# A change to a kernel

A Trainium2 kernel in Tile for eight cores. Each change is traced through the code before it is run; then its result is given, and at the end why.

## The inputs

From the reference program:

~~~python
D_MODEL = 1024
BATCH = 1
SEQ = 1024
DEPTH = 1
CTX_LEN = 256
GRID_W = 64
POOL_WIDTH = D_MODEL
POOL_GROUPS = 4
POOL_GROUP_DIM = POOL_WIDTH // POOL_GROUPS
POOL_WINDOWS = (2, 4, 8, 16)
N_HEADS = 16
QK_NOPE = 128
QK_ROPE = 64
V_DIM = 128
Q_LORA = 256
KV_LORA = 128
MLA_WIDTH = N_HEADS * V_DIM
ROPE_THETA = 10000.0
Q_BLOCK = 128
NORM_EPS = 1e-6
IN_SPLITS = (POOL_WIDTH, POOL_WIDTH, Q_LORA, KV_LORA + QK_ROPE, MLA_WIDTH, D_MODEL, D_MODEL)
IN_WIDTH = sum(IN_SPLITS)
kernel_name = "hybrid_pool_mla_prefix_dit_block"
_drawn_inputs = setup_float32
def setup_float32(seed: int = 0) -> dict:
    key = jax.random.key(0)
    ks = jax.random.split(key, 20)
    f32 = jnp.float32
    n = lambda k, shape, s: jax.random.normal(k, shape, f32) * s
    return {
        "x": n(ks[0], (BATCH, SEQ, D_MODEL), 1.0),
        "c": n(ks[1], (BATCH, D_MODEL), 1.0),
        "ctx": n(ks[2], (BATCH, CTX_LEN, D_MODEL), 1.0),
        "c_ctx": n(ks[3], (D_MODEL,), 1.0),
        "ada_w": n(ks[4], (DEPTH, D_MODEL, 3 * D_MODEL), D_MODEL ** -0.5),
        "ada_b": n(ks[5], (DEPTH, 3 * D_MODEL), 0.02),
        "norm_g": 1.0 + n(ks[6], (DEPTH, D_MODEL), 0.05),
        "w_in": n(ks[7], (DEPTH, D_MODEL, IN_WIDTH), D_MODEL ** -0.5),
        "b_gate": n(ks[8], (DEPTH, 2 * D_MODEL), 0.02),
        "w_pool": n(ks[9], (DEPTH, POOL_GROUPS, POOL_GROUP_DIM, POOL_GROUP_DIM), POOL_GROUP_DIM ** -0.5),
        "pool_scale": 1.0 + n(ks[10], (DEPTH, POOL_WIDTH), 0.1),
        "q_norm_g": 1.0 + n(ks[11], (DEPTH, Q_LORA), 0.05),
        "w_qb": n(ks[12], (DEPTH, Q_LORA, N_HEADS * (QK_NOPE + QK_ROPE)), Q_LORA ** -0.5),
        "kv_norm_g": 1.0 + n(ks[13], (DEPTH, KV_LORA), 0.05),
        "w_kvb": n(ks[14], (DEPTH, KV_LORA, N_HEADS * (QK_NOPE + V_DIM)), KV_LORA ** -0.5),
        "w_proj_pool": n(ks[15], (DEPTH, POOL_WIDTH, D_MODEL), POOL_WIDTH ** -0.5),
        "w_proj_mla": n(ks[16], (DEPTH, MLA_WIDTH, D_MODEL), MLA_WIDTH ** -0.5),
        "w_out": n(ks[17], (DEPTH, D_MODEL, D_MODEL), D_MODEL ** -0.5),
        "final_g": 1.0 + n(ks[18], (D_MODEL,), 0.05),
    }
def setup_float32(seed=0):
    import zlib
    import numpy as np
    out = dict(_drawn_inputs(seed))
    spreads = {}
    factors = {'ctx': 8.0,
     'ada_b': 4.093,
     'norm_g': 2.679,
     'b_gate': 8.0,
     'q_norm_g': 8.0,
     'kv_norm_g': 8.0}
    for name, (base, spread) in spreads.items():
        noise = np.random.default_rng([zlib.crc32(name.encode()), seed]).standard_normal(out[name].shape)
        drawn = base * np.exp(spread * noise) if base else spread * noise
        out[name] = __import__('jax').numpy.asarray(drawn.astype(out[name].dtype))
    for name, factor in factors.items():
        out[name] = (out[name] * factor).astype(out[name].dtype)
    return out
def setup_inputs():
    return {k: jnp.asarray(v).astype(jnp.bfloat16) for k, v in setup_float32(0).items()}
~~~

## The kernel

This version passes the check below. Parts that the changes do not touch are left out, as marked.

~~~python
import contextlib
import numpy as np
from concourse import mybir
import concourse.bass as bass
from concourse.libnrt import PhysicalAddress
from concourse.masks import make_identity
from concourse.replica_groups import get_dma_mask_from_physical, logical_to_physical_core_id
F32 = mybir.dt.float32
BF = mybir.dt.bfloat16
F16 = mybir.dt.float16
AF = mybir.ActivationFunctionType
ALU = mybir.AluOpType
AX = mybir.AxisListType
GROUPS = [list(range(8))]
SYNC = (mybir.DependencyClass.Sync, mybir.DependencyReason.DATA)
def input_shard_spec():
    cores = ("core_a", "core_b", "hbm")
    return {
        "ctx": (None, cores, None),
        "ada_w": (None, None, cores),
        "ada_b": (None, cores),
    }
def _tables():
    grid_w, half = 64, 32
    t_row = np.repeat(np.arange(16, dtype=np.float32), grid_w)
    t_col = np.tile(np.arange(grid_w, dtype=np.float32), 16)
# ... lines 27 to 31 left out
    tab = np.zeros((8, 128, 1040), np.float16)
# ... lines 33 to 55 left out
def kernel(tc, ins, outs):
    with contextlib.ExitStack() as es:
        E = mybir.EngineType
        es.enter_context(tc.manual_schedule(engines={E.PE, E.DVE, E.Activation, E.SP, E.Pool}))
        _body(tc, ins, outs, es)
def _body(tc, ins, outs, es):
# ... lines 62 to 68 left out
    at = es.enter_context(tc.sbuf_pool(name="at", bufs=2))
    a1 = es.enter_context(tc.sbuf_pool(name="a1", bufs=1))
    psr = es.enter_context(tc.psum_pool(name="psr", bufs=1))
    es0 = contextlib.ExitStack()
    ps0 = es0.enter_context(tc.psum_pool(name="ps0", bufs=5))
    def s_tile(shape, dt, name):
        return ps0.tile(shape, dt, name=name, tag="s")
    vec = sb.tile([16, 128], BF, name="vec")
    vec1 = sb.tile([11, 128], BF, name="vec1")
    vec2 = sb.tile([11, 128], BF, name="vec2")
    def rows(ap):
        return ap.rearrange("(k p) -> k p", p=128)
    nc.sync.dma_start(out=vec[0:8, :], in_=rows(ins["c"][0]))
    nc.scalar.dma_start(out=vec[8:16, :], in_=rows(ins["c_ctx"]))
    ada = wp.tile([128, 8, 384], BF, name="ada", tag="wch")
# ... lines 84 to 86 left out
    xh = sb.tile([48, 1024], BF, name="xh")
    nc.scalar.dma_start(out=xh[0:32, :], in_=ins["ctx"][0])
    pid = nc.sync.partition_id()
    xo = sb.tile([128, 1024], BF, name="xo")
# ... lines 91 to 94 left out
    wqkv = wp.tile([128, 8, 448], BF, name="wqkv", tag="wch")
    nc.sync.dma_start(out=wqkv[:, 0:4, :], in_=w_in[:, 0:4, 2048:2496])
    idb = sb.tile([128, 128], BF, name="idb")
    make_identity(nc, idb[:])
    mhalf = sb.tile([128, 4], F32, name="mhalf")
    nc.gpsimd.memset(mhalf[:], -0.5)
    warm = sb.tile([128, 1], F32, name="warm")
# ... lines 102 to 104 left out
    idh = sb.tile([128, 128], F16, name="idh")
    nc.vector.tensor_copy(idh[:], idb[:])
    st = sb.tile([128, 8], F32, name="st")
    nc.vector.memset(st[:], 1.0)
    s3 = sb.tile([128, 4], F32, name="s3")
    nc.vector.memset(s3[:], 1.0)
    ones_b = sb.tile([128, 128], BF, name="ones_b")
    nc.vector.memset(ones_b[:], 1.0)
    ones_h = sb.tile([128, 128], F16, name="ones_h")
# ... lines 114 to 117 left out
    qrp = sb.tile([128, 16, 128], F16, name="qrp")
    cka = sb.tile([128, 10, 129], F16, name="cka")
    nc.gpsimd.memset(qrp[:], 0.0)
    nc.gpsimd.memset(cka[:, :, 128:129], 1.0)
    def dummies(n):
        pdm = psr.tile([128, 384], F32, name="pdm", tag="f")
        for _ in range(n):
            nc.tensor.matmul(pdm[:], lhsT=ones_b[:], rhs=ada[:, 0, :], start=True, stop=True, skip_group_check=True)
    pv = s_tile([128, 16], BF, "pv")
    nc.tensor.transpose(pv[:], vec[:], idb[0:16, 0:16])
    vc = sb.tile([128, 16], F32, name="vc")
    nc.vector.tensor_copy(vc[:], pv[:])
    th = sb.tile([128, 16], F32, name="th")
    nc.scalar.activation(th[:], vc[:], AF.Tanh, scale=0.5)
    nc.vector.tensor_scalar(th[:], th[:], 0.5, 0.5, ALU.mult, ALU.add)
    sc = sb.tile([128, 2, 8], F16, name="sc")
# ... lines 134 to 136 left out
    vc1 = sb.tile([128, 11], F32, name="vc1")
# ... lines 138 to 144 left out
    adm = sb.tile([128, 3, 2], F32, name="adm")
# ... lines 146 to 148 left out
    vc2 = sb.tile([128, 11], F32, name="vc2")
    ps_half = sb.tile([128, 8], F32, name="ps_half")
    dummies(7)
    junk = sb.tile([128, 1024], BF, name="junk")
    junk2 = sb.tile([48, 1024], BF, name="junk2")
    nc.scalar.activation(junk[:], xo[:], AF.Square, scale=1.0 / 32, accum_out=st[:, 0:1])
    adg = sb.tile([128, 8, 6], F32, name="adg")
# ... lines 156 to 165 left out
    dgx = sb.tile([128, 128], F16, name="dgx")
    nc.vector.tensor_scalar(dgx[:], idh[:], st[:, 2:3], None, ALU.mult)
    dgh = sb.tile([48, 48], F16, name="dgh")
# ... lines 169 to 172 left out
    for ks in ((0, 1, 2), (3, 4, 5, 6), (7,)):
        t = s_tile([128, len(ks), 128], F32, "pxo") if len(ks) > 1 else psr.tile([128, 1, 128], F32, name="pxo7", tag="sm")
# ... lines 175 to 180 left out
    def held(dma, src):
        tc.add_manual_dep(dma.ins, src.ins.name, mybir.DependencyInfo(*SYNC), reason="exchange goes first")
    held(nc.sync.dma_start(out=wqkv[:, 4:8, :], in_=w_in[:, 4:8, 2048:2496]), adm_i)
    tab = sb.tile([128, 1040], F16, name="tab")
    nc.sync.dma_start(out=tab[:], in_=d_tab[bass.ds(pid, 1)].rearrange("r p t -> (r p) t"))
    wqbt, wkvt = [], []
    for g in range(4):
        t = sb.tile([128, 2, 768], BF, name=f"wqb{g}")
        wqbt.append(t)
        t = sb.tile([128, 1024], BF, name=f"wkv{g}")
        wkvt.append(t)
    def load_g(g):
        d1 = nc.sync.dma_start(out=wqbt[g][:], in_=w_qb[:, :, g * 768:(g + 1) * 768])
        d2 = nc.sync.dma_start(out=wkvt[g][:], in_=ins["w_kvb"][0][:, g * 1024:(g + 1) * 1024])
        return [d1, d2]
    load_g(0)
    load_g(1)
    W = {}
    def load_w(nm, col, k0, dst=None, after=None, ah=0):
        t = dst if dst is not None else wp.tile([128, 8, 512], BF, name="wch", tag="wch")
        src = ins[nm][0].rearrange("(k p) c -> p k c", p=128)[:, k0:k0 + 8, col:col + 512]
        for hh in range(2):
            d = nc.sync.dma_start(out=t[:, hh * 4:(hh + 1) * 4, :], in_=src[:, hh * 4:(hh + 1) * 4, :])
            if after is not None and hh == ah:
                held(d, after)
        W[(nm, col, k0)] = t
    qan = sb.tile([128, 256], F16, name="qan")
    qaT = sb.tile([128, 2, 128], F16, name="qaT")
    qnT = sb.tile([128, 16, 128], F16, name="qnT", tag="A")
    qtT = sb.tile([128, 16, 128], F16, name="qtT")
    wkT = sb.tile([128, 16, 128], BF, name="wkT", tag="G")
    wqr = sb.tile([128, 2, 16, 64], BF, name="wqr", tag="B")
    qraw = sb.tile([128, 8, 128], F16, name="qraw", tag="D")
    rtmp = sb.tile([128, 8, 128], F16, name="rtmp", tag="E")
    ctmp = sb.tile([128, 8, 128], F16, name="ctmp", tag="F")
    bg = sb.tile([16, 128], BF, name="bg")
    bgT = sb.tile([128, 16], F32, name="bgT")
    fg = sb.tile([1, 1024], BF, name="fg")
    rot_t = tab[:, 384:512]
    def q0(g):
        hs = slice(g * 4, g * 4 + 4)
        for k in range(2):
            nc.gpsimd.tensor_copy(wqr[:, k, hs], wqbt[g][:, k, :].rearrange("p (h c) -> p h c", c=192)[:, :, 128:192])
    def qA(g, alloc, copy):
        pw = alloc([128, 4, 128], BF, "pw")
        for j in range(4):
            nc.tensor.transpose(pw[:, j, :], wkvt[g][:, j * 256:j * 256 + 128], idb[:])
        copy(wkT[:, g * 4:g * 4 + 4, :], pw[:])
    def qB(g, alloc, copy):
        pn = alloc([128, 4, 128], F32, "pn")
        for j in range(4):
            for k in range(2):
                nc.tensor.matmul(pn[:, j, :], lhsT=wqbt[g][:, k, j * 192:j * 192 + 128], rhs=qaT[:, k, :],
                                 start=(k == 0), stop=(k == 1))
        copy(qnT[:, g * 4:g * 4 + 4, :], pn[:])
    def qC(g, alloc):
        pr = alloc([128, 2, 128], F32, "pr")
        for j in range(2):
            for k in range(2):
                nc.tensor.matmul(pr[:, j, :], lhsT=wqr[:, k, g * 4 + 2 * j:g * 4 + 2 * j + 2, :].rearrange("p a c -> p (a c)"),
                                 rhs=qaT[:, k, :], start=(k == 0), stop=(k == 1))
        nc.scalar.copy(qraw[:, g * 2:g * 2 + 2, :], pr[:])
    def qD(g, alloc):
        pt = alloc([128, 4, 128], F32, "pt")
        for j in range(4):
            h = g * 4 + j
            nc.tensor.matmul(pt[:, j, :], lhsT=wkT[:, h, :], rhs=qnT[:, h, :], start=True, stop=True)
        nc.scalar.copy(qtT[:, g * 4:g * 4 + 4, :], pt[:])
    def qE_mm(g, alloc):
        gs = slice(g * 2, g * 2 + 2)
        prr = alloc([128, 2, 128], F32, "prr")
        nc.tensor.matmul(prr[:], lhsT=rot_t, rhs=qraw[:, gs, :], start=True, stop=True)
        return prr
    def qE_ev(g, prr, eng):
        gs = slice(g * 2, g * 2 + 2)
        cosb = tab[:, 128:256].unsqueeze(1).to_broadcast([128, 2, 128])
        sinb = tab[:, 256:384].unsqueeze(1).to_broadcast([128, 2, 128])
        eng.tensor_tensor(ctmp[:, gs, :], qraw[:, gs, :], cosb, ALU.mult)
        nc.vector.tensor_tensor(rtmp[:, gs, :], prr[:], sinb, ALU.mult)
        qv = qrp[:].rearrange("p (a two) t -> p a two t", two=2)
        eng.tensor_tensor(qv[0:64, gs, 0, :], ctmp[0:64, gs, :], rtmp[0:64, gs, :], ALU.add)
        eng.tensor_tensor(qv[64:128, gs, 1, :], ctmp[64:128, gs, :], rtmp[64:128, gs, :], ALU.add)
    def qE(g, alloc, eng):
        qE_ev(g, qE_mm(g, alloc), eng)
    kall = sb.tile([128, 8, 320], F16, name="kall")
    with tc.collective(replica_groups=GROUPS, shared_outs=[kall[:]], sems=1) as cc:
        AB = sb.tile([128, 2, 8, 2], F32, name="AB")
        nc.vector.scalar_tensor_tensor(AB[:, 0], av[:, 8:16, :], 1.0,
                                       vc1[:, 0:8].unsqueeze(2).to_broadcast([128, 8, 2]), ALU.add, ALU.mult)
        nc.vector.tensor_copy(AB[:, 1], av[:, 0:8, :])
        hx = sb.tile([128, 8, 176], F16, name="hx")
        for k in range(3):
            nc.vector.tensor_scalar(hx[:, k, 8:136], pxo[k], AB[:, 0, k, 0:1], AB[:, 1, k, 0:1], ALU.mult, ALU.add)
        for k in range(3, 8):
            nc.scalar.activation(hx[:, k, 8:136], pxo[k], AF.Identity, bias=AB[:, 1, k, 0:1], scale=AB[:, 0, k, 0:1])
        tmpc = sb.tile([128, 8, 48], F32, name="tmpc")
        nc.vector.tensor_tensor(tmpc[:, :, 0:32], pxh[:, :, 0:32], AB[:, 0, :, 1:2].to_broadcast([128, 8, 32]), ALU.mult)
        nc.vector.tensor_tensor(hx[:, :, 144:176], tmpc[:, :, 0:32], AB[:, 1, :, 1:2].to_broadcast([128, 8, 32]), ALU.add)
        pq = s_tile([128, 192], F32, "pq")
        for n, k in enumerate((0, 3, 1, 4, 2, 5, 6, 7)):
            nc.tensor.matmul(pq[:], lhsT=hx[:, k, 8:136], rhs=wqkv[:, k, 256:448], start=(n == 0), stop=(n == 7))
        pc = s_tile([32, 192], F32, "pc")
# ... lines 283 to 287 left out
        pay = sb.tile([128, 256], F16, name="pay")
        payc = sb.tile([32, 256], F16, name="payc")
        krr = sb.tile([128, 64], F32, name="krr")
        r3 = sb.tile([128, 3], F32, name="r3")
        nc.scalar.activation(junk[:, 0:128], pq[:, 0:128], AF.Square, scale=128 ** -0.5, accum_out=s3[:, 0:1])
        nc.vector.tensor_copy(krr[:], pq[:, 128:192])
        t1 = sb.tile([128, 64], F32, name="t1")
        t2 = sb.tile([128, 64], F32, name="t2")
        kv4 = krr[:].rearrange("p (s h j) -> p s h j", s=2, h=2)
        sn4 = tab[:, 64:128].rearrange("p (s h j) -> p s h j", s=2, h=2)
        t24 = t2[:].rearrange("p (s h j) -> p s h j", s=2, h=2)
        nc.vector.tensor_tensor(t1[:], krr[:], tab[:, 0:64], ALU.mult)
        nc.vector.tensor_scalar(s3[:, 0:1], s3[:, 0:1], 1e-6, None, ALU.add)
        nc.gpsimd.tensor_tensor(r3[:, 0:1], s3[:, 0:1], mhalf[:, 0:1], ALU.pow)
        nc.vector.tensor_tensor(t24[:, :, 0, :], kv4[:, :, 1, :], sn4[:, :, 0, :], ALU.mult)
        nc.vector.tensor_tensor(t24[:, :, 1, :], kv4[:, :, 0, :], sn4[:, :, 1, :], ALU.mult)
        nc.vector.tensor_tensor(pay[:, 128:192], t1[:], t2[:], ALU.add)
        nc.vector.tensor_copy(pay[:, 0:128], pq[:, 0:128])
        nc.scalar.activation(junk[0:32, 0:128], pc[:, 0:128], AF.Square, scale=128 ** -0.5, accum_out=s3[0:32, 1:2])
        nc.vector.tensor_scalar(s3[:, 1:2], s3[:, 1:2], 1e-6, None, ALU.add)
        nc.gpsimd.tensor_tensor(r3[:, 1:2], s3[:, 1:2], mhalf[:, 0:1], ALU.pow)
        nc.vector.tensor_copy(pay[:, 192:256], pay[:, 128:192])
        nc.scalar.copy(payc[:, 0:192], pc[:])
        nc.scalar.copy(payc[:, 192:256], payc[:, 128:192])
        nc.scalar.activation(junk[:, 0:256], pqq[:], AF.Square, scale=1.0 / 16, accum_out=s3[:, 2:3])
        dgk = sb.tile([128, 128], F16, name="dgk")
        nc.vector.tensor_scalar(dgk[:], idh[:], r3[:, 0:1], None, ALU.mult)
        nc.vector.tensor_scalar(s3[:, 2:3], s3[:, 2:3], 1e-6, None, ALU.add)
        nc.gpsimd.tensor_tensor(r3[:, 2:3], s3[:, 2:3], mhalf[:, 0:1], ALU.pow)
        dgc = sb.tile([32, 32], F16, name="dgc")
        nc.vector.tensor_scalar(dgc[:], idh[0:32, 0:32], r3[0:32, 1:2], None, ALU.mult)
        ppr = s_tile([128, 160], F32, "ppr")
        ppt = s_tile([128, 160], F32, "ppt")
# ... lines 321 to 324 left out
        mine = sb.tile([128, 2, 160], F16, name="mine")
# ... lines 326 to 334 left out
        dgq = sb.tile([128, 128], F16, name="dgq")
# ... lines 336 to 340 left out
        for j in range(2):
            nc.vector.tensor_scalar(qaT[:, j, :], pqa[:, j, :], vc2[:, j:j + 1], None, ALU.mult)
        qA(1, s_tile, nc.vector.tensor_copy)
        qB(0, s_tile, nc.scalar.copy)
        qC(0, s_tile)
        qB(1, s_tile, nc.vector.tensor_copy)
# ... lines 347 to 349 left out
        qD(1, s_tile)
        qE(1, s_tile, nc.gpsimd)
        cc.wait_inc(cc.sems[0], inc, acquire=[kall[:]])
    mb = tab[:, 1024:1040].unsqueeze(1).to_broadcast([128, 8, 16])
    nc.vector.tensor_tensor(tmpc[:, :, 32:48], pxh[:, :, 32:48], AB[:, 0, :, 0:1].to_broadcast([128, 8, 16]), ALU.mult)
    nc.gpsimd.tensor_tensor(tmpc[:, :, 32:48], tmpc[:, :, 32:48], AB[:, 1, :, 0:1].to_broadcast([128, 8, 16]), ALU.add)
    nc.gpsimd.tensor_tensor(hx[:, :, 0:8], tmpc[:, :, 32:40], mb[:, :, 0:8], ALU.mult)
    nc.gpsimd.tensor_tensor(hx[:, :, 136:144], tmpc[:, :, 40:48], mb[:, :, 8:16], ALU.mult)
    load_w("w_in", 2496, 0, after=mine_i, ah=1)
    load_g(2)
# ... lines 360 to 365 left out
    wpool = sb.tile([128, 4, 2, 256], BF, name="wpool")
    nc.sync.dma_start(out=wpool[:], in_=ins["w_pool"][0].rearrange("g (k p) d -> p g k d", p=128))
    load_w("w_in", 1536, 0)
    wo = [sb.tile([128, 8, 512], BF, name=f"wo{i}") for i in range(2)]
# ... lines 370 to 379 left out
    kcx = sb.tile([128, 2, 2, 128], F16, name="kcx")
    kal4 = kall[:].rearrange("p r (a t) -> p a r t", a=2)
    for a in range(2):
        nc.scalar.copy(kcx[:, a].rearrange("p b t -> p (b t)").rearrange("p (r t) -> p r t", t=32),
                       kal4[:, a, :, 128:160])
    def key(a, kt):
        return kall[:, kt, a * 160:a * 160 + 128] if kt < 8 else kcx[:, a, kt - 8, :]
    es0.close()
    psS = es.enter_context(tc.psum_pool(name="psS", bufs=1, reuse_waits="tile"))
    S = psS.tile([128, 2, 10, 128], F32, name="S")
    Sbank = S[:].rearrange("p a k q -> p (a k q)")
    zT = sb.tile([128, 16, 128], BF, name="zT")
    gm2 = sb.tile([128, 16, 128], BF, name="gm2")
    gp2 = sb.tile([128, 8, 128], BF, name="gp2")
    H = {}
    def scores(h):
        for kt in (range(10) if h % 2 == 0 else (2, 3, 4, 5, 6, 7, 8, 9, 0, 1)):
            shared = (kt >= 8) if h % 2 == 0 else (kt < 2)
            for a, q in enumerate((qtT, qrp)):
                m = nc.tensor.matmul(S[:, h % 2, kt, :], lhsT=key(a, kt), rhs=q[:, h, :], start=(a == 0), stop=(a == 1), skip_group_check=True)
                if h and not shared:
                    for d in (H[h - 1]["dmax"], H[h - 1]["dsub"]):
                        tc.declare_no_dep(m.ins, d.ins, reason="other banks")
    def d_max(h):
        mx = at.tile([128, 128], BF, name="mx", tag="mx")
        d = nc.vector.tensor_reduce(mx[:], S[:, h % 2].rearrange("p k q -> p q k"), axis=AX.X, op=ALU.max)
        H[h] = dict(mx=mx, dmax=d)
        return d
    def p_maxT(h):
        pm = psr.tile([128, 128], BF, name="pm", tag="sm")
        nc.tensor.transpose(pm[:], H[h]["mx"][:], idb[:])
        H[h]["pm"] = pm
    def d_maxT(h):
        pm = H[h]["pm"]
        nm = at.tile([128, 1], F32, name="nm", tag="nm")
        nc.vector.reduce_max(nm[:], pm[:], axis=AX.X)
        D = at.tile([128, 128], BF, name="D", tag="D")
        nc.vector.tensor_scalar(D[:], idb[:], nm[:], None, ALU.mult)
        H[h]["D"] = D
    def p_bcast(h):
        pb = psr.tile([128, 128], F32, name="pb", tag="sm")
        nc.tensor.matmul(pb[:], lhsT=ones_b[:], rhs=H[h]["D"][:], start=True, stop=True)
        mbc = at.tile([128, 128], F32, name="mbc", tag="mbc")
        nc.scalar.copy(mbc[:], pb[:])
        H[h]["mbc"] = mbc
    def d_sub(h):
        sx = at.tile([128, 10, 128], F32, name="sx", tag="sx")
        H[h]["dsub"] = nc.vector.tensor_tensor(sx[:], S[:, h % 2], H[h]["mbc"][:].unsqueeze(1).to_broadcast([128, 10, 128]), ALU.subtract)
        H[h]["sx"] = sx
        return H[h]["dsub"]
    def a_exp(h):
        P = at.tile([128, 10, 128], BF, name="P", tag="P")
        nc.scalar.activation(P[:], H[h]["sx"][:], AF.Exp, scale=192 ** -0.5)
        H[h]["P"] = P
    def p_pv(h):
        po = psr.tile([128, 129], F32, name="po", tag="po")
        for kt in range(10):
            nc.tensor.matmul(po[:], lhsT=H[h]["P"][:, kt, :], rhs=cka[:, kt, :], start=(kt == 0), stop=(kt == 9))
        H[h]["po"] = po
    def d_rcp(h):
        ri = at.tile([128, 1], F32, name="ri", tag="ri")
        nc.vector.reciprocal(ri[:], H[h]["po"][:, 128:129])
        H[h]["ri"] = ri
    def a_oc(h):
        ri = H[h]["ri"]
        oc = at.tile([128, 128], F16, name="oc", tag="oc")
        nc.scalar.activation(oc[:], H[h]["po"][:, 0:128], AF.Copy, scale=ri[:])
        H[h]["oc"] = oc
    def p_oT(h):
        poT = psr.tile([128, 128], F16, name="poT", tag="sm")
        nc.tensor.transpose(poT[:], H[h]["oc"][:], idh[:])
        H[h]["poT"] = poT
    def a_oT(h):
        poT = H[h]["poT"]
        ocT = at.tile([128, 128], F16, name="ocT", tag="ocT")
        nc.scalar.copy(ocT[:], poT[:])
        H[h]["ocT"] = ocT
    def p_wv(h):
        pz = psr.tile([128, 128], F32, name="pz", tag="sm")
        g, j = h // 4, h % 4
        nc.tensor.matmul(pz[:], lhsT=wkvt[g][:, j * 256 + 128:j * 256 + 256], rhs=H[h]["ocT"][:], start=True, stop=True)
        H[h]["pz"] = pz
    def d_z(h):
        nc.vector.scalar_tensor_tensor(zT[:, h, :], H[h]["pz"][:], 0.5, gm2[:, h, :], ALU.mult, ALU.mult)
    def f_alloc(shape, dt, name):
        return psr.tile(shape, dt, name=name, tag="f")
    def f_gate(dst, base, g):
        w = W[("w_in", base, 0)]
        box = {}
        def mm(j, k):
            def go():
                if not box:
                    box["p"] = f_alloc([128, 4, 128], F32, "pg")
                nc.tensor.matmul(box["p"][:, j, :], lhsT=w[:, k, j * 128:(j + 1) * 128], rhs=hx[:, k, 8:136],
                                 start=(k == 0), stop=(k == 7))
            return go
        def evac():
            tg = at.tile([128, 4, 128], F16, name="tg", tag="tg")
            xg = at.tile([128, 4, 128], F16, name="xg", tag="xg")
            nc.scalar.activation(tg[:], box["p"][:], AF.Tanh, scale=0.5)
            nc.scalar.copy(xg[:], box["p"][:])
            nc.gpsimd.tensor_tensor(tg[:], tg[:], xg[:], ALU.mult)
            nc.gpsimd.tensor_tensor(dst[:, g * 4:(g + 1) * 4, :], tg[:], xg[:], ALU.add)
        return [mm(j, k) for j in range(4) for k in range(8)], evac
    uT = sb.tile([128, 8, 144], F32, name="uT")
    dT = sb.tile([128, 8, 128], F16, name="dT")
    zpT = sb.tile([128, 8, 128], BF, name="zpT")
    def pool_part(g):
        src = uT[:, 2 * g:2 * g + 2, :]
        width = 144
        for lv in range(g + 1):
            step = 1 << lv
            dst = a1.tile([128, 2, 144], F32, name=f"pl{lv % 2}", tag=f"pl{lv % 2}")
            width -= step
            nc.gpsimd.tensor_tensor(dst[:, :, 0:width], src[:, :, 0:width], src[:, :, step:step + width], ALU.add)
            src = dst
        o = 8 - (1 << g)
        m = a1.tile([128, 2, 128], F32, name="plm", tag="plm")
        cb = tab[:, 512 + g * 128:640 + g * 128].unsqueeze(1).to_broadcast([128, 2, 128])
        nc.gpsimd.tensor_tensor(m[:], src[:, :, o:o + 128], cb, ALU.mult)
        nc.gpsimd.tensor_tensor(dT[:, 2 * g:2 * g + 2, :], m[:], uT[:, 2 * g:2 * g + 2, 8:136], ALU.subtract)
    def f_u(tiles):
        box = {}
        def mm(n, ct, k):
            def go():
                if not box:
                    box["p"] = f_alloc([128, len(tiles), 144], F32, "pu")
                w = W[("w_in", 512 * (ct // 4), 0)]
                c0 = (ct % 4) * 128
                nc.tensor.matmul(box["p"][:, n, :], lhsT=w[:, k, c0:c0 + 128], rhs=hx[:, k, 0:144],
                                 start=(k == 0), stop=(k == 7))
            return go
        def evac():
            nc.scalar.copy(uT[:, tiles[0]:tiles[-1] + 1, :], box["p"][:])
            for g in range(4):
                if 2 * g + 1 in tiles:
                    pool_part(g)
        return [mm(n, ct, k) for n, ct in enumerate(tiles) for k in range(8)], evac
    def f_pool(hf):
        box = {}
        def mm(j, k):
            def go():
                if not box:
                    box["p"] = psr.tile([128, 4, 128], F32, name="pp", tag="po")
                g, e = (hf * 4 + j) // 2, j % 2
                nc.tensor.matmul(box["p"][:, j, :], lhsT=wpool[:, g, k, e * 128:(e + 1) * 128], rhs=dT[:, 2 * g + k, :],
                                 start=(k == 0), stop=(k == 1))
            return go
        def evac():
            for j in range(4):
                ct = hf * 4 + j
                nc.vector.scalar_tensor_tensor(zpT[:, ct, :], box["p"][:, j, :], ps_half[:, ct:ct + 1], gp2[:, ct, :], ALU.mult, ALU.mult)
        return [mm(j, k) for j in range(4) for k in range(2)], evac
    late = {}
    def lazy(name, shape, dt, tag):
        if name not in late:
            late[name] = sb.tile(shape, dt, name=name, tag=tag)
        return late[name]
    def f_m(i):
        w = W[("w_in", 4544 + 512 * i, 0)]
        box = {}
        def mm(j, k):
            def go():
                if not box:
                    box["p"] = f_alloc([128, 4, 128], F32, "pmg")
                nc.tensor.matmul(box["p"][:, j, :], lhsT=w[:, k, j * 128:(j + 1) * 128], rhs=hx[:, k, 8:136], start=(k == 0), stop=(k == 7))
            return go
        def evac():
            thm = lazy("thm", [128, 4, 512], F16, "A")
            for j in range(4):
                nc.scalar.activation(thm[:, i, j * 128:(j + 1) * 128], box["p"][:, j, :], AF.Tanh, scale=0.5, bias=bgT[:, i * 4 + j:i * 4 + j + 1])
        return [mm(j, k) for j in range(4) for k in range(8)], evac
    def f_pp(i):
        w = W[("w_proj_pool", 512 * i, 0)]
        box = {}
        def mm(j, k):
            def go():
                if not box:
                    box["p"] = f_alloc([128, 4, 128], F32, "py")
                nc.tensor.matmul(box["p"][:, j, :], lhsT=w[:, k, j * 128:(j + 1) * 128], rhs=zpT[:, k, :], start=(k == 0), stop=(k == 7))
            return go
        def evac():
            mgp = lazy("mgp", [128, 2, 512], BF, "B")
            nc.vector.scalar_tensor_tensor(mgp[:, i, :], late["thm"][:, i, :], 1.0, box["p"][:].rearrange("p a t -> p (a t)"), ALU.add, ALU.mult)
        return [mm(j, k) for j in range(4) for k in range(8)], evac
    gbc = sb.tile([128, 1024], F32, name="gbc")
    fgb = sb.tile([128, 1024], BF, name="fgb")
    Dgs = []
    for hf in range(2):
        Dg = a1.tile([128, 4, 128], F16, name=f"Dg{hf}")
        for j in range(4):
            nc.gpsimd.tensor_scalar(Dg[:, j, :], idh[:], av[:, 16 + hf * 4 + j, 0:1], 0.5, ALU.mult, ALU.mult)
        Dgs.append(Dg)
    def po_alloc(shape, dt, name):
        return psr.tile(shape, dt, name=name, tag="po")
    def f_rows(hf):
        box = {}
        Dg = Dgs[hf]
        def go():
            box["p"] = po_alloc([128, 512], F32, "pgb")
            nc.tensor.matmul(box["p"][:], lhsT=ones_h[:], rhs=Dg[:].rearrange("p a b -> p (a b)"), start=True, stop=True)
        def evac():
            nc.scalar.copy(gbc[:, hf * 512:(hf + 1) * 512], box["p"][:])
        return [go], evac
    def f_fg(hf):
        box = {}
        def go():
            box["p"] = po_alloc([128, 512], F32, "pfg")
            nc.tensor.matmul(box["p"][:], lhsT=ones_b[0:1, :], rhs=fg[:, hf * 512:(hf + 1) * 512], start=True, stop=True)
        def evac():
            nc.scalar.copy(fgb[:, hf * 512:(hf + 1) * 512], box["p"][:])
        return [go], evac
    def qp(fn, g, *a):
        return [lambda: fn(g, po_alloc, *a)], None
    def qe(g):
        box = {}
        def go():
            box["p"] = qE_mm(g, po_alloc)
        return [go], lambda: qE_ev(g, box["p"], nc.gpsimd)
    fillers = {
        0: [f_gate(gm2, 2496, 0)],
        1: [f_gate(gm2, 3008, 1), qp(qA, 2, nc.scalar.copy)],
        2: [f_u([0, 1, 2]), qp(qB, 2, nc.scalar.copy)],
        3: [f_u([3, 4, 5]), qp(qC, 2)],
        4: [f_u([6, 7]), qp(qD, 2)],
        5: [f_gate(gm2, 3520, 2), qe(2)],
        6: [f_gate(gp2, 1024, 0), qp(qA, 3, nc.scalar.copy)],
        7: [f_gate(gp2, 1536, 1), qp(qB, 3, nc.scalar.copy)],
        8: [f_gate(gm2, 4032, 3), qp(qC, 3)],
        9: [f_m(0), qp(qD, 3)],
# ... lines 610 to 615 left out
    def fgroup(s, i):
        fs = fillers.get(s, [])
        return fs[i] if i < len(fs) else ([], None)
    pm_ins = []
    def pm_mm(hs):
        for h in hs:
            for j in range(8):
                w = W[("w_proj_mla", 512 * (j // 4), 8 * (h // 8))]
                m = nc.tensor.matmul(Sbank[:, j * 128:(j + 1) * 128], lhsT=w[:, h % 8, (j % 4) * 128:(j % 4 + 1) * 128],
                                     rhs=zT[:, h, :], start=(h == 0 and j % 4 == 0), stop=(h == 15), skip_group_check=True)
                pm_ins.append(m)
                for d in ("dmax", "dsub"):
                    if d in H.get(15, {}):
                        tc.declare_no_dep(m.ins, H[15][d].ins, reason="other banks")
    def keys_rows():
        for g in range(2):
            pk = psr.tile([128, 5, 128], F16, name="pk", tag=("po", "sm")[g])
            for j in range(5):
                nc.tensor.transpose(pk[:, j, :], key(0, g * 5 + j), idh[:])
            nc.scalar.copy(cka[:, g * 5:(g + 1) * 5, 0:128], pk[:])
    pend = []
    for s in range(0, 16):
        scores(s)
        for ev in pend:
            ev()
        if 2 <= s:
            p_oT(s - 2)
        if 1 <= s:
            a_exp(s - 1)
        if 2 <= s:
            a_oT(s - 2)
        if s == 0:
            keys_rows()
        mm0, ev0 = fgroup(s, 0)
        mm1, ev1 = fgroup(s, 1)
        na = 8 if s == 0 else (len(mm0) * 10) // 16
        for f in mm0[:na]:
            f()
        if s == 15:
            pm_mm(range(0, 3))
        d = d_max(s)
        if s == 15:
            for m in pm_ins:
                tc.declare_no_dep(d.ins, m.ins, reason="other banks")
        if 1 <= s:
            p_pv(s - 1)
            d_rcp(s - 1)
            a_oc(s - 1)
        p_maxT(s)
        d_maxT(s)
        if s:
            for f in mm0[na:]:
                f()
        if s == 15:
            pm_mm((3,))
        p_bcast(s)
        if s == 0:
            f, ev = f_rows(0)
            f[0]()
            ev()
            for f in mm0[na:]:
                f()
            f, ev = f_rows(1)
            f[0]()
            ev()
        if s == 1:
            pbg = psr.tile([128, 16], BF, name="pbg", tag="po")
            nc.tensor.transpose(pbg[:], bg[:], idb[0:16, 0:16])
            nc.vector.tensor_scalar(bgT[:], pbg[:], 0.5, None, ALU.mult)
        if s == 15:
            pm_mm(range(4, 7))
        for f in mm1:
            f()
        if 2 <= s:
            p_wv(s - 2)
        if s == 5:
            q0(3)
        if s == 1:
            q0(2)
        d = d_sub(s)
        if s == 15:
            for m in pm_ins:
                tc.declare_no_dep(d.ins, m.ins, reason="other banks")
        if 2 <= s:
            d_z(s - 2)
        if s in (9, 10, 11, 12):
            i, kk = (s - 9) // 2, ((s - 9) % 2) * 4
            nc.gpsimd.tensor_tensor(wo[i][:, kk:kk + 4, :], wo[i][:, kk:kk + 4, :],
                                    gbc[:, i * 512:(i + 1) * 512].unsqueeze(1).to_broadcast([128, 4, 512]), ALU.mult)
        pend = [ev for ev in (ev0, ev1) if ev is not None]
    fall = [wp.tile([128, 8, 512], BF, name="fall", tag="wch") for _ in range(2)]
    for f in fall:
        nc.gpsimd.memset(f[:], 0.0)
    a_exp(15)
    p_oT(14)
    a_oT(14)
    pm_mm(range(7, 10))
    p_pv(15)
    p_wv(14)
    d_rcp(15)
    a_oc(15)
    d_z(14)
    pm_mm(range(10, 13))
    p_oT(15)
    a_oT(15)
    pm_mm((13,))
    p_wv(15)
    d_z(15)
    pm_mm((14,))
    mgT = sb.tile([128, 8, 128], BF, name="mgT", tag="E")
    thm, mgp = late["thm"], late["mgp"]
    pm_mm((15,))
    sf = sb.tile([128, 4], F32, name="sf")
    py2 = []
    for i in range(2):
        t = psr.tile([128, 512], F32, name="pw2", tag=("po", "f")[i])
        nc.tensor.matmul(t[:], lhsT=idb[:], rhs=xo[:, i * 512:(i + 1) * 512], start=True, stop=False)
        py2.append(t)
    pdm = psr.tile([128, 512], F32, name="pdm", tag="sm")
    for i in range(2):
        tm = a1.tile([128, 512], BF, name=f"tm{i}")
        nc.vector.scalar_tensor_tensor(tm[:], thm[:, 2 + i, :], 1.0, Sbank[:, i * 512:(i + 1) * 512], ALU.add, ALU.mult)
        nc.vector.tensor_tensor(mgT[:, i * 4:(i + 1) * 4, :].rearrange("p a t -> p (a t)"), tm[:], mgp[:, i, :], ALU.add)
    for n in range(4):
        nc.tensor.matmul(pdm[:], lhsT=idb[:], rhs=xo[:, 0:512], start=True, stop=True, skip_group_check=True)
    for k0 in (0, 4):
        for i in range(2):
            for k in range(k0, k0 + 4):
                nc.tensor.matmul(py2[i][:], lhsT=mgT[:, k, :], rhs=wo[i][:, k, :], start=False, stop=(k == 7))
    for i in range(2):
        nc.scalar.activation(junk[:, i * 512:(i + 1) * 512], py2[i][:], AF.Square, scale=1.0 / 32, accum_out=sf[:, i:i + 1])
    nc.vector.scalar_tensor_tensor(sf[:, 2:3], sf[:, 0:1], 1e-6, sf[:, 1:2], ALU.add, ALU.add)
    nc.gpsimd.tensor_tensor(sf[:, 3:4], sf[:, 2:3], mhalf[:, 0:1], ALU.pow)
    fin = sb.tile([128, 1024], BF, name="fin", tag="F")
    with tc.collective(replica_groups=GROUPS, shared_outs=[f[:] for f in fall], sems=2) as cc:
        for i in range(2):
            sl = slice(i * 512, (i + 1) * 512)
            nc.vector.scalar_tensor_tensor(fin[:, sl], py2[i][:], sf[:, 3:4], fgb[:, sl], ALU.mult, ALU.mult)
        for arm in tc.SwitchCoreId([mybir.EngineType.Pool], n=128):
            rank = arm.logical % 8
            first = arm.logical - rank
            phys = [logical_to_physical_core_id(first + r) for r in range(8)]
            masks = [get_dma_mask_from_physical(p, phys[0]) if p != phys[0] else 0xFFFF for p in phys]
            to = PhysicalAddress.from_phys(phys[0])
            for i in range(2):
# ... lines 761 to 768 left out
~~~

## The check

Each version is built for the chip and then run in the instruction-level simulator with its race detector on. The run must end, and the outputs must be finite and agree with the reference within bounds. A version can fail by a data race, a semaphore race, a deadlock, NaN or inf, wrong values, a read of memory that it has not written, or a refusal by the build. The simulator fills memory that was never written with NaN and refuses most reads of bytes that still belong to an earlier tile. Tile gives a tile its slot at its first write; tiles of one tag take their slots in the order in which the code first writes them, while other ready work may be reordered; a deadlock over slots is found when the kernel is built.

## Change 1, to the kernel above

~~~diff
--- before.py
+++ after.py
@@ -260,6 +260,16 @@
         qv = qrp[:].rearrange("p (a two) t -> p a two t", two=2)
         eng.tensor_tensor(qv[0:64, gs, 0, :], ctmp[0:64, gs, :], rtmp[0:64, gs, :], ALU.add)
         eng.tensor_tensor(qv[64:128, gs, 1, :], ctmp[64:128, gs, :], rtmp[64:128, gs, :], ALU.add)
+    def qE_act(g, prr):
+        gs = slice(g * 2, g * 2 + 2)
+        nc.scalar.copy(rtmp[:, gs, :], prr[:])
+        cosb = tab[:, 128:256].unsqueeze(1).to_broadcast([128, 2, 128])
+        sinb = tab[:, 256:384].unsqueeze(1).to_broadcast([128, 2, 128])
+        nc.gpsimd.tensor_tensor(ctmp[:, gs, :], qraw[:, gs, :], cosb, ALU.mult)
+        nc.gpsimd.tensor_tensor(rtmp[:, gs, :], rtmp[:, gs, :], sinb, ALU.mult)
+        qv = qrp[:].rearrange("p (a two) t -> p a two t", two=2)
+        nc.gpsimd.tensor_tensor(qv[0:64, gs, 0, :], ctmp[0:64, gs, :], rtmp[0:64, gs, :], ALU.add)
+        nc.gpsimd.tensor_tensor(qv[64:128, gs, 1, :], ctmp[64:128, gs, :], rtmp[64:128, gs, :], ALU.add)
     def qE(g, alloc, eng):
         qE_ev(g, qE_mm(g, alloc), eng)
     kall = sb.tile([128, 8, 320], F16, name="kall")
@@ -397,9 +407,9 @@
             shared = (kt >= 8) if h % 2 == 0 else (kt < 2)
             for a, q in enumerate((qtT, qrp)):
                 m = nc.tensor.matmul(S[:, h % 2, kt, :], lhsT=key(a, kt), rhs=q[:, h, :], start=(a == 0), stop=(a == 1), skip_group_check=True)
-                if h and not shared:
-                    for d in (H[h - 1]["dmax"], H[h - 1]["dsub"]):
-                        tc.declare_no_dep(m.ins, d.ins, reason="other banks")
+                if h:
+                    for n in (("dsub1",) if shared else ("dmax", "dsub0", "dsub1")):
+                        tc.declare_no_dep(m.ins, H[h - 1][n].ins, reason="other banks")
     def d_max(h):
         mx = at.tile([128, 128], BF, name="mx", tag="mx")
         d = nc.vector.tensor_reduce(mx[:], S[:, h % 2].rearrange("p k q -> p q k"), axis=AX.X, op=ALU.max)
@@ -419,14 +429,18 @@
     def p_bcast(h):
         pb = psr.tile([128, 128], F32, name="pb", tag="sm")
         nc.tensor.matmul(pb[:], lhsT=ones_b[:], rhs=H[h]["D"][:], start=True, stop=True)
-        mbc = at.tile([128, 128], F32, name="mbc", tag="mbc")
-        nc.scalar.copy(mbc[:], pb[:])
-        H[h]["mbc"] = mbc
+        H[h]["pb"] = pb
     def d_sub(h):
         sx = at.tile([128, 10, 128], F32, name="sx", tag="sx")
-        H[h]["dsub"] = nc.vector.tensor_tensor(sx[:], S[:, h % 2], H[h]["mbc"][:].unsqueeze(1).to_broadcast([128, 10, 128]), ALU.subtract)
+        parts = (slice(8, 10), slice(0, 8)) if h % 2 == 0 else (slice(0, 2), slice(2, 10))
+        for n, b in enumerate(parts):
+            nb = b.stop - b.start
+            d = nc.vector.tensor_tensor(sx[:, b, :], S[:, h % 2, b, :], H[h]["pb"][:].unsqueeze(1).to_broadcast([128, nb, 128]), ALU.subtract)
+            H[h][f"dsub{n}"] = d
+            if h == 15:
+                for m in pm_ins:
+                    tc.declare_no_dep(d.ins, m.ins, reason="other banks")
         H[h]["sx"] = sx
-        return H[h]["dsub"]
     def a_exp(h):
         P = at.tile([128, 10, 128], BF, name="P", tag="P")
         nc.scalar.activation(P[:], H[h]["sx"][:], AF.Exp, scale=192 ** -0.5)
@@ -446,7 +460,7 @@
         nc.scalar.activation(oc[:], H[h]["po"][:, 0:128], AF.Copy, scale=ri[:])
         H[h]["oc"] = oc
     def p_oT(h):
-        poT = psr.tile([128, 128], F16, name="poT", tag="sm")
+        poT = psr.tile([128, 128], F16, name="poT", tag="po")
         nc.tensor.transpose(poT[:], H[h]["oc"][:], idh[:])
         H[h]["poT"] = poT
     def a_oT(h):
@@ -455,7 +469,7 @@
         nc.scalar.copy(ocT[:], poT[:])
         H[h]["ocT"] = ocT
     def p_wv(h):
-        pz = psr.tile([128, 128], F32, name="pz", tag="sm")
+        pz = psr.tile([128, 128], F32, name="pz", tag="po")
         g, j = h // 4, h % 4
         nc.tensor.matmul(pz[:], lhsT=wkvt[g][:, j * 256 + 128:j * 256 + 256], rhs=H[h]["ocT"][:], start=True, stop=True)
         H[h]["pz"] = pz
@@ -520,15 +534,17 @@
         def mm(j, k):
             def go():
                 if not box:
-                    box["p"] = psr.tile([128, 4, 128], F32, name="pp", tag="po")
+                    box["p"] = psr.tile([128, 4, 128], F32, name="pp", tag="sm")
                 g, e = (hf * 4 + j) // 2, j % 2
                 nc.tensor.matmul(box["p"][:, j, :], lhsT=wpool[:, g, k, e * 128:(e + 1) * 128], rhs=dT[:, 2 * g + k, :],
                                  start=(k == 0), stop=(k == 1))
             return go
         def evac():
+            tp = a1.tile([128, 4, 128], F32, name="tp", tag="tp")
             for j in range(4):
                 ct = hf * 4 + j
-                nc.vector.scalar_tensor_tensor(zpT[:, ct, :], box["p"][:, j, :], ps_half[:, ct:ct + 1], gp2[:, ct, :], ALU.mult, ALU.mult)
+                nc.scalar.activation(tp[:, j, :], box["p"][:, j, :], AF.Copy, scale=ps_half[:, ct:ct + 1])
+            nc.gpsimd.tensor_tensor(zpT[:, hf * 4:hf * 4 + 4, :], tp[:], gp2[:, hf * 4:hf * 4 + 4, :], ALU.mult)
         return [mm(j, k) for j in range(4) for k in range(2)], evac
     late = {}
     def lazy(name, shape, dt, tag):
@@ -572,6 +588,8 @@
         Dgs.append(Dg)
     def po_alloc(shape, dt, name):
         return psr.tile(shape, dt, name=name, tag="po")
+    def sm_alloc(shape, dt, name):
+        return psr.tile(shape, dt, name=name, tag="sm")
     def f_rows(hf):
         box = {}
         Dg = Dgs[hf]
@@ -584,18 +602,15 @@
     def f_fg(hf):
         box = {}
         def go():
-            box["p"] = po_alloc([128, 512], F32, "pfg")
+            box["p"] = sm_alloc([128, 512], F32, "pfg")
             nc.tensor.matmul(box["p"][:], lhsT=ones_b[0:1, :], rhs=fg[:, hf * 512:(hf + 1) * 512], start=True, stop=True)
         def evac():
             nc.scalar.copy(fgb[:, hf * 512:(hf + 1) * 512], box["p"][:])
         return [go], evac
     def qp(fn, g, *a):
-        return [lambda: fn(g, po_alloc, *a)], None
+        return [lambda: fn(g, sm_alloc, *a)], None
     def qe(g):
-        box = {}
-        def go():
-            box["p"] = qE_mm(g, po_alloc)
-        return [go], lambda: qE_ev(g, box["p"], nc.gpsimd)
+        return [lambda: qE_act(g, qE_mm(g, sm_alloc))], None
     fillers = {
         0: [f_gate(gm2, 2496, 0)],
         1: [f_gate(gm2, 3008, 1), qp(qA, 2, nc.scalar.copy)],
@@ -624,7 +639,7 @@
                 m = nc.tensor.matmul(Sbank[:, j * 128:(j + 1) * 128], lhsT=w[:, h % 8, (j % 4) * 128:(j % 4 + 1) * 128],
                                      rhs=zT[:, h, :], start=(h == 0 and j % 4 == 0), stop=(h == 15), skip_group_check=True)
                 pm_ins.append(m)
-                for d in ("dmax", "dsub"):
+                for d in ("dmax", "dsub0", "dsub1"):
                     if d in H.get(15, {}):
                         tc.declare_no_dep(m.ins, H[15][d].ins, reason="other banks")
     def keys_rows():
@@ -633,95 +648,95 @@
             for j in range(5):
                 nc.tensor.transpose(pk[:, j, :], key(0, g * 5 + j), idh[:])
             nc.scalar.copy(cka[:, g * 5:(g + 1) * 5, 0:128], pk[:])
-    pend = []
+    pend = None
     for s in range(0, 16):
         scores(s)
-        for ev in pend:
-            ev()
-        if 2 <= s:
-            p_oT(s - 2)
-        if 1 <= s:
-            a_exp(s - 1)
-        if 2 <= s:
-            a_oT(s - 2)
         if s == 0:
             keys_rows()
         mm0, ev0 = fgroup(s, 0)
         mm1, ev1 = fgroup(s, 1)
-        na = 8 if s == 0 else (len(mm0) * 10) // 16
+        if 2 <= s:
+            p_wv(s - 2)
+        for f in mm1:
+            f()
+        dve_pend = 13 < s
+        if pend is not None and not dve_pend:
+            pend()
+        if 1 <= s:
+            a_exp(s - 1)
+        if ev1 is not None:
+            ev1()
+        na = 8 if s == 0 else 26 - 2 * len(mm1) if s < 2 else 26 - max(1, len(mm1))
+        na = min(na, len(mm0) * 5 // 6)
+        na = min(na, 18)
+        nb = min(na + 3, len(mm0))
         for f in mm0[:na]:
             f()
         if s == 15:
-            pm_mm(range(0, 3))
+            pm_mm((0, 1))
         d = d_max(s)
         if s == 15:
             for m in pm_ins:
                 tc.declare_no_dep(d.ins, m.ins, reason="other banks")
+        if 2 <= s:
+            d_z(s - 2)
+        p_maxT(s)
+        d_maxT(s)
+        for f in mm0[na:nb]:
+            f()
         if 1 <= s:
             p_pv(s - 1)
             d_rcp(s - 1)
             a_oc(s - 1)
-        p_maxT(s)
-        d_maxT(s)
-        if s:
-            for f in mm0[na:]:
-                f()
-        if s == 15:
-            pm_mm((3,))
+        if pend is not None and dve_pend:
+            pend()
         p_bcast(s)
         if s == 0:
             f, ev = f_rows(0)
             f[0]()
             ev()
-            for f in mm0[na:]:
-                f()
+        for f in mm0[nb:]:
+            f()
+        if s == 0:
             f, ev = f_rows(1)
             f[0]()
             ev()
-        if s == 1:
             pbg = psr.tile([128, 16], BF, name="pbg", tag="po")
             nc.tensor.transpose(pbg[:], bg[:], idb[0:16, 0:16])
             nc.vector.tensor_scalar(bgT[:], pbg[:], 0.5, None, ALU.mult)
+        d_sub(s)
         if s == 15:
-            pm_mm(range(4, 7))
-        for f in mm1:
-            f()
-        if 2 <= s:
-            p_wv(s - 2)
+            pm_mm((2,))
+        if 1 <= s:
+            p_oT(s - 1)
+            a_oT(s - 1)
         if s == 5:
             q0(3)
         if s == 1:
             q0(2)
-        d = d_sub(s)
-        if s == 15:
-            for m in pm_ins:
-                tc.declare_no_dep(d.ins, m.ins, reason="other banks")
-        if 2 <= s:
-            d_z(s - 2)
         if s in (9, 10, 11, 12):
             i, kk = (s - 9) // 2, ((s - 9) % 2) * 4
             nc.gpsimd.tensor_tensor(wo[i][:, kk:kk + 4, :], wo[i][:, kk:kk + 4, :],
                                     gbc[:, i * 512:(i + 1) * 512].unsqueeze(1).to_broadcast([128, 4, 512]), ALU.mult)
-        pend = [ev for ev in (ev0, ev1) if ev is not None]
+        pend = ev0
     fall = [wp.tile([128, 8, 512], BF, name="fall", tag="wch") for _ in range(2)]
     for f in fall:
         nc.gpsimd.memset(f[:], 0.0)
     a_exp(15)
-    p_oT(14)
-    a_oT(14)
-    pm_mm(range(7, 10))
+    pm_mm((3, 4))
+    p_wv(14)
+    d_z(14)
+    pm_mm((5, 6, 7))
     p_pv(15)
-    p_wv(14)
     d_rcp(15)
     a_oc(15)
-    d_z(14)
-    pm_mm(range(10, 13))
+    pm_mm((8, 9))
     p_oT(15)
     a_oT(15)
-    pm_mm((13,))
+    pm_mm((10, 11))
     p_wv(15)
     d_z(15)
-    pm_mm((14,))
+    pm_mm((12, 13, 14))
     mgT = sb.tile([128, 8, 128], BF, name="mgT", tag="E")
     thm, mgp = late["thm"], late["mgp"]
     pm_mm((15,))
~~~

### Trace

1. Hunks, in order.
 - `qE_act`: ScalarE copies `prr` to `rtmp`, then Pool multiplies and adds in SBUF into `qrp`.
 - `scores`: shared keys drop only the edge to `dsub1`; the others drop `dmax`, `dsub0` and `dsub1`.
 - `p_bcast`/`d_sub`: `mbc` is gone. Two subtractions read `S` and `pb` (tag `sm`).
 - `p_oT`, `p_wv`: tag `sm` becomes `po`.
 - `f_pool`: tag `po` becomes `sm`; evacuation goes through ScalarE into `tp`, then Pool.
 - `f_fg`, `qp`, `qe`: tag `sm`.
 - `pm_mm`: names `dsub0`, `dsub1`.
 - Main loop: `mm1` comes first, `ev1` runs at once, `pend` holds only `ev0` and is delayed when `13 < s`; `na` has a new formula and `nb` is new; the tail is reordered.

2. `qE_act` operands. `nc.scalar.copy(rtmp[:, gs, :], prr[:])` is a PSUM read by ScalarE. The Pool instructions use `qraw`, `tab`, `ctmp`, `rtmp` and `qrp`, all SBUF, so Pool touches no PSUM. `qC(2)` writes `qraw` at s=3 and `qe(2)` reads it at s=5. Heads 8 to 11 of `qrp` are first scored at s=8. Closed.

3. `S` banks. `S` is 2×10×128×4 = 10240 bytes, five banks. Even head: kt 0-3 in bank 0, 4-7 in bank 1, 8-9 in bank 2. Odd head: kt 0-1 in bank 2, 2-5 in bank 3, 6-9 in bank 4. For an even head `dsub0` covers 8:10 (bank 2) and `dsub1` covers 0:8 (banks 0, 1). For an odd head `dsub0` covers 0:2 (bank 2) and `dsub1` covers 2:10 (banks 3, 4). Shared matmuls of head h write bank 2 and drop only `dsub1` of h-1, which never touches bank 2. Edges to `dmax` and `dsub0` stay. The non-shared matmuls write the other two banks of their own half. No bank conflict.

4. `pm_mm` edges at s=15. `Sbank[:, 0:1024]` is banks 0 and 1; head 15 reads banks 2 to 4. Matmuls issued before `d_sub(15)` are handled inside `d_sub`, later ones by the names `dsub0`, `dsub1` in `H[15]`. The names agree. Head 14's reads of banks 0 and 1 keep their edges.

5. `d_sub` operands: `tensor_tensor(sx[:, b, :], S[:, h % 2, b, :], H[h]["pb"][:]...)`. Both tensor inputs are now in PSUM. The PSUM page of the Trainium skill says a VectorE instruction may take at most one, and that trn2 reads the second as zeros without an error. On the chip the maximum would then not be subtracted. Whether the builder refuses this, or the simulator computes it plainly, is not settled by printed lines. It is a real fault of the version, with its symptom here open.

6. Tag `sm`, one slot (`psr` has `bufs=1`). At a middle step, s=6: `qA(3)` writes `pw`, its copy follows at once; then `pm`, read by `reduce_max`; then `pb`, read by both subtractions; then the next step's `mm1`. Does `f_pool` break this? If it is entry 1 of a step, its `ev1()` comes before `p_maxT`. In the old code `f_pool` could not be entry 0, since its `po` tile would be written before `p_pv` took `po` and evacuated only in the next step. So it is entry 1, and closes.

7. Tag `po`. At s=2: `p_wv(0)` writes `pz`; `d_z(0)` reads it after `d_max(2)`; `p_pv(1)` writes `po`; `d_rcp(1)`, `a_oc(1)` read it; `p_oT(1)` writes `poT`; `a_oT(1)` reads it before `p_wv(1)` at s=3. Each reader is issued before the next tile's first write. At s=0 the sequence is `pk`, `pgb`, `pgb`, `pbg`, each evacuated at once. In the tail `p_wv(14)`, `d_z(14)`, `p_pv(15)`, `d_rcp`, `a_oc`, `p_oT(15)`, `a_oT`, `p_wv(15)`, `d_z(15)` keep the rule.

8. Tag `f`, one slot. `f_gate`, `f_u`, `f_m`, `f_pp` all allocate it at their first matmul, and as entry 0 they are evacuated by `pend` in the next step. First trips: at s=1, `pend()` evacuates `f_gate(gm2, 2496, 0)` before `for f in mm0[:na]`. Here len(mm0)=32 and len(mm1)=1, so na=min(24, 26, 18)=18. Fine. At s=5 `pend()` evacuates `f_u([6, 7])` before `f_gate(gm2, 3520, 2)` starts. Fine.

9. Steps with `dve_pend = 13 < s`, that is s=14 and s=15. Now `pend()` comes after `mm0[:na]`, `d_max`, `p_maxT`, `p_pv`, `d_rcp` and `a_oc`. Does step 14 start an `f` tile while step 13's is unread? The filler entries for steps 10 onward are left out, so the question is what the printed lines force.

10. Units of tag `f` still to place after s=9. Printed entries 0 to 9 contain only `f_m(0)` of its kind. `thm` has four rows, rows 0 and 1 read by `f_pp(0)` and `f_pp(1)` and rows 2 and 3 by the final `thm[:, 2 + i, :]`. `mgp` has two rows, both read at the end. So `f_m(1)`, `f_m(2)`, `f_m(3)`, `f_pp(0)`, `f_pp(1)` remain: five units.

11. Steps they may occupy. After the loop nothing calls `pend`, so a unit at s=15 would never be evacuated in the old code. Two `f` units in one old step would write the second tile before either evacuation, which ran only in the next step. The old code passes, and every printed step has one `f` unit, so likely the five units fill s=10 to 14, one each. Steps 13 and 14 then both hold one.

12. Which entry is step 13's? If entry 1, its new `ev1()` would run at once and clear the slot. Every printed step has the `f` unit as entry 0. Entry 0 at 13 would otherwise be a short unit. `f_pool` is excluded there by step 6. `f_fg` as entry 0 would write `sm` and be evacuated only by `pend()` at s=14, after `p_maxT(14)` takes `sm`: a cycle of its own. A `qp` or `qe` unit there, or an empty entry, remains conceivable but unlikely.

13. Run s=14. PE issues `scores(14)`, `p_wv(12)`, `mm1`, then the first matmul of `mm0[:18]`, which first writes a new `f` tile. It waits for the release of step 13's `f` tile. That tile's reader is the evacuation in the later `pend()`. By dependency order the last unit kinds are `f_pp`, whose evacuation is a DVE `scalar_tensor_tensor`, issued after `d_rcp(13)`. `d_rcp(13)` reads `po` written by `p_pv(13)`, which sits on PE behind the waiting matmul. `manual_schedule` names PE and DVE, so neither order changes. PE waits for DVE and DVE waits for PE: a cycle, with one slot.

14. Would another evacuation kind avoid it? An `f_m` reader on ScalarE is issued after `a_oc(13)`, which also needs `p_pv(13)`. Same cycle.

15. Step 15: no `f` filler can be there, so the late `pend()` is harmless; `pw2` with tag `f` comes after it.

16. `tp` in `a1` is 2048 bytes per partition, and removing two `mbc` buffers returns 1024. The growth is small and the total cannot be formed. `bgT` is now made at s=0, before its first use in the evacuation of `f_m(0)` at s=10.

17. Weighing. The two-PSUM-input subtraction could give a refusal, or non-finite or wrong results, if the builder or simulator models the rule. The `f` slot cycle at s=14 likely follows from the printed order and the count of units, and is found while the kernel is built, before any value is computed. The forecast is a deadlock.

Verdict before the run: it deadlocks (chance of passing: 6 in 100).

### Result

The version was refused by the build.

~~~text
AssertionError: tensor_tensor: in0 and in1 cannot both be in PSUM; an instruction reads at most one non-scalar input from PSUM (copy one to SBUF first)
~~~

## Trying a fix

Step 5 found this fault: in0 of the message is `S[:, h % 2, b, :]`, in1 is `H[h]["pb"]`. A repair supplies the maximum from SBUF, so `mbc` returns. The build stopped before step 13's separate `f` cycle; evacuating before the matmuls at s=14 removes it.

~~~diff
--- before.py
+++ after.py
@@ -430,5 +430,7 @@
         pb = psr.tile([128, 128], F32, name="pb", tag="sm")
         nc.tensor.matmul(pb[:], lhsT=ones_b[:], rhs=H[h]["D"][:], start=True, stop=True)
-        H[h]["pb"] = pb
+        mbc = at.tile([128, 128], F32, name="mbc", tag="mbc")
+        nc.scalar.copy(mbc[:], pb[:])
+        H[h]["mbc"] = mbc
     def d_sub(h):
         sx = at.tile([128, 10, 128], F32, name="sx", tag="sx")
@@ -436,5 +438,5 @@
         for n, b in enumerate(parts):
             nb = b.stop - b.start
-            d = nc.vector.tensor_tensor(sx[:, b, :], S[:, h % 2, b, :], H[h]["pb"][:].unsqueeze(1).to_broadcast([128, nb, 128]), ALU.subtract)
+            d = nc.vector.tensor_tensor(sx[:, b, :], S[:, h % 2, b, :], H[h]["mbc"][:].unsqueeze(1).to_broadcast([128, nb, 128]), ALU.subtract)
             H[h][f"dsub{n}"] = d
             if h == 15:
@@ -660,5 +662,5 @@
         for f in mm1:
             f()
-        dve_pend = 13 < s
+        dve_pend = 14 < s
         if pend is not None and not dve_pend:
             pend()
~~~

Both subtractions keep one PSUM input, and the ScalarE copy releases `sm` before the next step's `mm1`. At s=14 `pend()` now precedes the new `f` tile; only s=15, which likely has no filler, delays it. The two `mbc` buffers take 1024 bytes per partition, beside the 2048 of `tp`, and the whole total is not printed. Space, or a fault in the left-out filler placement, is the remaining risk; a pass is more likely. Chance of passing: 77 in 100.

The patched version passed the check.

The run confirms that the three edits together pass; it was not run on a chip. The `mbc` copy cures the refusal. The patch gives up part of the change: the direct read of `pb`, and at s=14 the late `pend()`. The `dve_pend` edit was not tested alone, so that the cycle of step 13 would have shown is not proven. "step 13's separate `f` cycle" rests on left-out fillers, and is likely only.

## Why change 1 failed

The rule that decides is the limit of one PSUM tensor input for a VectorE instruction; the message states it, and the PSUM page of the Trainium skill gives the same limit. `pb` is a full [128, 128] tensor, so the exemption for pointer scalars does not cover it. Before the change, the ScalarE copy into the SBUF tile `mbc` protected the subtraction. The assertion fires when the instruction is created, first for the `dsub0` part of `d_sub(0)`.

On a chip. The build refuses this version, so no program exists and nothing reaches a chip.

The trace in hindsight. Step 5 cited the rule, then left the "symptom here open". Step 17 ranked the fault below a slot cycle because that "is found while the kernel is built, before any value is computed". The operand check also belongs to the build, and an assertion at the call comes before any scheduling of slots. That `d_sub(0)` runs in the first trip could be read beforehand; that the build asserts the rule is known only from the message.

Steps 9 to 14 name a second fault, from the late `pend()` on the one-slot tag `f`. The patched version calls `pend()` before `mm0` at s=14, so its pass does not show whether the cycle would have appeared. A weak link is step 12, which takes the entry of step 13's unit by likelihood ("remains conceivable but unlikely"), since the filler entries from s=10 on are not printed. The evacuation kind is not a gap: step 13 takes the DVE reader and step 14 the ScalarE reader.

Step 6 takes `f_pool` to be entry 1 because the kernel before the change passed, which is indirect, since its filler entries are not printed. The pass of the patched version agrees with it.

To carry over. When a change removes a PSUM-to-SBUF copy and feeds its source straight to a two-input VectorE instruction, check the memory of the other tensor input first. If both tensor inputs are in PSUM, pointer scalars not counted, rank the build's operand refusal ahead of any slot deadlock.
